# A change to a kernel

A Trainium2 kernel in Tile. Each change is traced through the code before it is run; then its result is given, and at the end why.

## The inputs

From the reference program:

~~~python
D_MODEL = 1024
BATCH = 1
SEQ = 2048
DEPTH = 2
GRID_W = 64
CTX_LEN = 256
EPS = 1e-6
NEG_INF = -1e30
f32 = jnp.float32
SSD_HEADS = 16
SSD_HEAD_DIM = 64
SSD_GROUPS = 2
SSD_STATE = 128
SSD_CONV = 5
SSD_CHUNK = 128
SSD_INNER = SSD_HEADS * SSD_HEAD_DIM
SSD_BC = SSD_GROUPS * SSD_STATE
SSD_XBC = SSD_INNER + 2 * SSD_BC
ATT_HEADS = 16
ATT_KV_HEADS = 4
ATT_HEAD_DIM = 64
WINDOW = 128
ATT_BLOCK = 128
ROPE_THETA = 10000.0
ATT_Q = ATT_HEADS * ATT_HEAD_DIM
ATT_KV = 2 * ATT_KV_HEADS * ATT_HEAD_DIM
EVEN_SPLITS = [SSD_INNER,
               SSD_INNER + SSD_XBC,
               SSD_INNER + SSD_XBC + 2 * SSD_HEADS,
               SSD_INNER + SSD_XBC + 2 * SSD_HEADS + ATT_Q,
               SSD_INNER + SSD_XBC + 2 * SSD_HEADS + ATT_Q + ATT_KV]
EVEN_IN = SSD_INNER + SSD_XBC + 2 * SSD_HEADS + ATT_Q + ATT_KV + ATT_Q
EVEN_OUT = SSD_INNER + ATT_Q
S5_WIDTH = 1024
S5_GROUP_CH = 16
S5_GROUPS = S5_WIDTH // S5_GROUP_CH
S5_STATE = 64
N_ODD = DEPTH // 2
~~~

The reference program's inputs, by name, type and shape:

~~~text
x: float32 [1, 2048, 1024]
c: float32 [1, 1024]
ctx: float32 [1, 256, 1024]
c_ctx: float32 [1024]
e_norm_w: float32 [1, 1024]
e_ada_w: float32 [1, 1024, 3072]
e_ada_b: float32 [1, 3072]
e_w_in: float32 [1, 1024, 5152]
e_conv_w: float32 [1, 5, 1536]
e_conv_b: float32 [1, 1536]
e_dt_bias: float32 [1, 2, 16]
e_a_log: float32 [1, 2, 16]
e_d_skip: float32 [1, 16]
e_ssd_norm_w: float32 [1, 1024]
e_sink: float32 [1, 16]
e_w_out: float32 [1, 2048, 1024]
o_norm_w: float32 [1, 1024]
o_ada_w: float32 [1, 1024, 3072]
o_ada_b: float32 [1, 3072]
o_w_in: float32 [1, 1024, 2048]
o_lam_re: float32 [1, 2, 64, 64]
o_lam_im: float32 [1, 2, 64, 64]
o_log_step: float32 [1, 2, 64]
o_b_re: float32 [1, 64, 64, 16]
o_b_im: float32 [1, 64, 64, 16]
o_c_re: float32 [1, 64, 16, 64]
o_c_im: float32 [1, 64, 16, 64]
o_d_skip: float32 [1, 1024]
o_glu_w: float32 [1, 1024, 1024]
o_glu_b: float32 [1, 1024]
o_w_out: float32 [1, 1024, 1024]
final_norm_w: float32 [1024]
~~~

## The kernel

This version passes the check below. Parts that the changes do not touch are left out, as marked.

~~~python
import numpy as np
from contextlib import ExitStack
import concourse.bass as bass
import concourse.tile as tile
from concourse import mybir
F32 = mybir.dt.float32
F32R = mybir.dt.float32r
BF = mybir.dt.bfloat16
I32 = mybir.dt.int32
AF = mybir.ActivationFunctionType
ALU = mybir.AluOpType
AX = mybir.AxisListType
PSUM = bass.MemoryType.PSUM
# ... lines 14 to 19 stand in the diff
NT = L // P
EPS = 1e-6
NH = 16
TT = 768
NEG = -1e30
def dap(t, off, dims):
    return bass.AP(tensor=t.tensor, offset=t.offset + off, ap=[list(d) for d in dims])
class Proj:
    def __init__(self, net, w, ld, xp, wp, pp, wb=3, lead=0.1):
        self.wb, self.lead = wb, lead
        self.net, self.w_d, self.ld, self.xp, self.wp, self.pp = net, w, ld, xp, wp, pp
        self.X = {}
    def feat(self, *a, **k):
        return Feat(self, *a, **k)
    def tok(self, *a, **k):
# ... lines 35 to 41 stand in the diff
        def load():
            for ch in todo[:2]:
                if ch not in rows:
                    rows[ch] = prep(ch)
        def builds():
            while True:
# ... lines 48 to 51 left out
                ch = todo.pop(0)
# ... lines 53 to 67 stand in the diff
                yield blk.cost
        for n, blk in enumerate(S[:K]):
            blk.end()
            if hook:
                hook(n)
        for n, blk in enumerate(S):
# ... lines 74 to 84 left out
            last = n + 1 < len(S) and S[n + 1].chunks != blk.chunks
            for ci, ch in enumerate(blk.chunks):
                while ch not in self.X:
                    next(bg)
                for _ in blk.chunk(ci, ch):
                    next(bg)
                if last:
                    del self.X[ch]
                yield blk.cost
# ... lines 94 to 104 stand in the diff
        for k in range(8):
            self.pj.net.mm3(ps[0:self.M], wh[:, k, :], wl[:, k, :], xh[:, k, :], xl[:, k, :], k == 0, k == 7)
            yield
        self.evac(ci, ps)
    def end(self):
# ... lines 110 to 114 left out
        pj = self.pj
# ... lines 116 to 118 left out
        xh, xl = self.pj.X[ch]
        for t in range(2):
            ps = self.pj.pp.tile([P, 256], F32, tag="mm", name="mm", bufs=2)
# ... lines 122 to 127 left out
class Net:
    def __init__(self, tc, ins, outs, dbg=None):
        self.tc, self.nc, self.i, self.o, self.dbg = tc, tc.nc, ins, outs, dbg or {}
        self.due, self.st, self.done = [], [], set()
    def scr(self, name, shape, dt=F32):
        if name in self.dbg:
            return self.dbg[name]
        return self.tc.dram_tile(shape, dt, name=name)[:]
    def pool(self, name, **kw):
        return self.tc.tile_pool(name=name, reuse_waits="tile", **kw)
    def rsqrt(self, pool, v, n, tag):
# ... lines 139 to 144 left out
        for _ in range(3):
# ... lines 146 to 148 left out
            nc.vector.tensor_tensor(y, y, t, ALU.mult)
# ... lines 150 to 162 stand in the diff
        mm = self.nc.tensor.matmul
        mm(ps, lhsT=ah, rhs=bh, start=first, stop=False)
        mm(ps, lhsT=ah, rhs=bl, start=False, stop=False)
        mm(ps, lhsT=al, rhs=bh, start=False, stop=last)
# ... lines 167 to 172 left out
            self.ident = c.tile([P, P], F32, name="ident")
# ... lines 174 to 181 left out
    def scratch(self):
# ... lines 183 to 207 left out
        self.gin_d = s("gin_d", [64, P, 512])
# ... lines 209 to 230 stand in the diff
    def modrow(self, tile_, l, m, p, c0=0, n=D):
        self.nc.sync.dma_start(tile_, dap(self.mod_d, ((0 if l == "e" else 6) + m * 3 + p) * D + c0, [[0, P], [1, n]]))
        return tile_
    def load_rows(self, x, src):
        for (r0, sr) in (src if isinstance(src, list) else [(0, src)]):
            self.nc.sync.dma_start(x[r0:r0 + sr.shape[0], :], sr)
    def row_scale(self, pool, xs, out, junk=None):
# ... lines 238 to 245 left out
    def x_load(self, pool, src):
        x = pool.tile([P, D], F32, name="xin", bufs=4)
        self.load_rows(x, src)
        return x
# ... lines 250 to 267 stand in the diff
                if j == 0:
                    yield
            nc.scalar.activation(xh[:, k:k + 2, :], xm, AF.Copy)
            self.lo(nc.vector, xl[:, k:k + 2, :], xm, xh[:, k:k + 2, :])
            yield
        out.append((xh, xl))
    def even_in(self):
        nc, i, tc = self.nc, self.i, self.tc
        with ExitStack() as st:
# ... lines 277 to 284 left out
            def xsrc(t):
                return i["ctx"][t * P:(t + 1) * P, :] if t < 2 else i["x"][(t - 2) * P:(t - 1) * P, :]
            T4 = lambda tag: sp.tile([P, D], F32, tag=tag, name=tag, bufs=2)
            rst = cp.tile([P, NT], F32, name="rst")
            x0 = []
            for t in range(6):
# ... lines 291 to 308 stand in the diff
                for kk in range(2):
                    nc.tensor.transpose(pt[:, kk, :], br[:, kk * P:(kk + 1) * P], self.ident)
                for m in range(2):
# ... lines 312 to 335 stand in the diff
                return t
# ... lines 337 to 340 left out
            tri_x = cp.tile([P, P], F32, name="trix")
# ... lines 342 to 352 stand in the diff
            scl = self.modrow(cp.tile([P, D], F32, name="scl"), "e", 0, 1)
            nwr = T4("y")
            nc.sync.dma_start(nwr, dap(i["e_norm_w"], 0, [[0, P], [1, D]]))
            nc.vector.scalar_tensor_tensor(scl, scl, 1.0, nwr, op0=ALU.add, op1=ALU.mult)
            dtb = row("dtb", i["e_dt_bias"], 32)
# ... lines 358 to 365 stand in the diff
            pj = Proj(self, w_in, 5152, xp, wp, pp)
            thr = lambda th: range(3 * th, 3 * th + 3)
            def silu_out(ps, out):
                tz = vp.tile([P, 256], F32, tag="tz", name="tz")
                nc.scalar.activation(tz, ps, AF.Tanh, scale=0.5)
                nc.vector.scalar_tensor_tensor(out, tz, 1.0, ps, op0=ALU.add, op1=ALU.mult)
            def conv_block(th, b):
# ... lines 373 to 384 left out
                def evac(ci, ps):
                    if ci == 0:
                        R = o["R"] = vp.tile([P, 904], F32, name="cR")
# ... lines 388 to 394 left out
                    nc.scalar.activation(o["R"][:, put(ci):put(ci) + 256], ps, AF.Copy)
                def conv():
                    R = o["R"]
                    if th < 2:
# ... lines 399 to 409 stand in the diff
                    nc.vector.scalar_tensor_tensor(tg[:, :n], tg[:, :n], 1.0, acc[:, :n], op0=ALU.add, op1=ALU.mult)
# ... lines 411 to 417 left out
                            ps = pp.tile([P, 4, P], F32, tag="tp", name="tp", bufs=2)
                            for q in range(m):
                                nc.tensor.transpose(ps[:, q, :], tg[:, (q0 + q) * P:(q0 + q + 1) * P], self.ident)
                            ev = vp.tile([P, 4, P], F32, tag="cE", name="cE")
# ... lines 422 to 433 left out
                            self._zt = vp.tile([P, 2, 256], F32, tag="cE", name="zt")
# ... lines 435 to 450 left out
                        self._zt = vp.tile([P, 2, 256], F32, tag="cE", name="zt")
# ... lines 452 to 460 left out
            def sequence():
# ... lines 462 to 466 left out
                return S
            def dtblk(th):
                dT = [None]
                def evac(ci, ps):
# ... lines 471 to 477 stand in the diff
            def stream1():
                yield from pj.stream(sequence(), prep, hook)
            FW = 2.0
            def stream2():
                Q = []
                for c in range(NT):
                    yield ("wait", ("xbc", 0 if c < 5 else 1 if c < 11 else 2))
                    st = {}
                    for q in range(4):
                        self.ssd_fa(c, q, st)
                        Q.append((c, q, st))
                        if len(Q) > 2:
                            self.ssd_fb(*Q.pop(0))
                        yield FW
                for x in Q:
                    self.ssd_fb(*x)
                    yield FW
                for c in (1, 0) + tuple(range(17, 1, -1)):
                    if c > 1:
                        yield ("wait", ("z", c // 6))
                    for _ in self.ssd_ba(c):
                        yield 1
                yield ("wait", ("z", 0))
                for c in (1, 0):
                    self.ssd_gt()
                    self.ssd_gate(c, None)
                    yield 2
# ... lines 505 to 511 stand in the diff
        self.due.append((self.clk + us, fn))
    def tick(self, us):
        self.clk += us
        while True:
# ... lines 516 to 520 left out
            x[1]()
# ... lines 522 to 529 stand in the diff
        while x in self.st and x[2] > 0:
            if x[3] is not None:
                if self.pe < x[3][1] if x[3][0] == "until" else x[3] not in self.done:
# ... lines 533 to 547 left out
        while x in self.st:
            x[2] = 1.0
            self.turn(x)
    def merge(self, main):
        for y in main:
# ... lines 553 to 559 stand in the diff
        while self.st:
# ... lines 561 to 564 left out
    def dt_part(self, th, dT, dtb, ab, tri_x, ones):
        nc, vp, pp = self.nc, self.vp, self.pp
        c0 = th * 6
        ps = pp.tile([P, 6, 32], F32, tag="tp", name="tp", bufs=2)
# ... lines 569 to 571 left out
        T = lambda n: vp.tile(sh, F32, name=n, bufs=1)
        dt = self.s_dt[:, c0:c0 + 6, :]
        bc = lambda r: r[:, None, :].to_broadcast(sh)
        V = nc.vector
# ... lines 576 to 579 left out
        V.tensor_scalar(s, e, 2.0, None, op0=ALU.add)
# ... lines 581 to 588 left out
        V.tensor_scalar(v, v, 0.0, None, op0=ALU.max)
        V.scalar_tensor_tensor(dt, u, 2.0, v, op0=ALU.mult, op1=ALU.add)
# ... lines 591 to 593 left out
            pf = pp.tile([P, 6, 32], F32, tag="mm", name="mm", bufs=2)
            nc.tensor.matmul(pf[:, :, 0:16], lhsT=self.maskU, rhs=v[:, :, 0:16], start=True, stop=True)
            nc.tensor.matmul(pf[:, :, 16:32], lhsT=tri_x, rhs=v[:, :, 16:32], start=True, stop=True)
            pt = pp.tile([P, 6, 32], F32, tag="tp", name="tp", bufs=2)
# ... lines 598 to 613 left out
                pr = pp.tile([P, 4, P], F32, tag="tp", name="tp", bufs=2)
# ... lines 615 to 620 left out
        nc, sp = self.nc, self.sp
        tk = slice(c * P, (c + 1) * P)
        xs = sp.tile([P, D], F32, name="xs", bufs=2)
# ... lines 624 to 630 left out
        nc, sp = self.nc, self.sp
        xw = sp.tile([P, D], F32, tag="xw", name="xw", bufs=2)
# ... lines 633 to 645 left out
        ps = self.pp.tile([P, 512], F32, tag="s3", name="st", bufs=3)
        nc.tensor.matmul(ps, lhsT=bt[:, g * P:(g + 1) * P], rhs=xw[:, gs], start=True, stop=True)
# ... lines 648 to 654 left out
        nc, pp = self.nc, self.pp
        ps = pp.tile([P, 512], F32, tag="s3", name="off", bufs=3)
        nc.tensor.matmul(ps, lhsT=ct[:, g, :], rhs=self.hst[d][:, g * 512:g * 512 + 512], start=True, stop=True)
# ... lines 658 to 661 left out
        nc, sp, pp = self.nc, self.sp, self.pp
        V, G = nc.vector, nc.gpsimd
# ... lines 664 to 677 left out
        cU, cL = st["c"]
# ... lines 679 to 681 left out
        rb = sp.tile(sh, F32, name="rb", bufs=2)
        nc.sync.dma_start(rf, dap(self.prow_d, (c * 32 + h0) * P, [[0, P], [P, 4], [1, P]]))
        nc.sync.dma_start(rb, dap(self.prow_d, (c * 32 + 16 + h0) * P, [[0, P], [P, 4], [1, P]]))
        col = lambda a, d: a[:, c, d * 16 + h0:d * 16 + h0 + 4][:, :, None].to_broadcast(sh)
# ... lines 686 to 699 left out
        nc, sp, pp = self.nc, self.sp, self.pp
        xs, ct, bt = st["l"]
# ... lines 702 to 704 left out
            st["py"] = pp.tile([P, 8, 64], F32, tag="yd", name="yd")
        py = st["py"]
# ... lines 707 to 721 left out
    def ssd_ba(self, c):
        nc, sp = self.nc, self.sp
        xs, ct, bt = self.ssd_load(c)
# ... lines 725 to 727 left out
        xw = self.ssd_xw(1, c, xs)
        h = self.ssd_decay(1, c)
        yield
        for g in range(2):
            gs = slice(g * 512, g * 512 + 512)
            if self.hst[1] is not None:
                t = sp.tile([P, 512], F32, tag="yt", name="yt", bufs=2)
                self.ssd_off(1, c, g, ct, t)
                nc.vector.tensor_tensor(y[:, gs], y[:, gs], t, ALU.add)
# ... lines 737 to 744 stand in the diff
            nc.sync.dma_start(self.yp_d[tk, :], y)
# ... lines 746 to 748 left out
    def ssd_gate(self, c, y):
        nc, sp = self.nc, self.sp
# ... lines 751 to 754 left out
        z = sp.tile([P, D], F32, tag="xw", name="z", bufs=2)
# ... lines 756 to 762 left out
        nc.scalar.activation(z, z, AF.Copy, scale=r)
        self.gz = c, z
    def ssd_gt(self):
        if self.gz is None:
            return
        nc, (c, z) = self.nc, self.gz
        self.gz = None
        for hb in range(2):
            ps = self.pp.tile([P, 4, P], F32, tag="tp", name="tp", bufs=2)
            for k in range(4):
                kk = hb * 4 + k
                nc.tensor.transpose(ps[:, k, :], z[:, kk * P:(kk + 1) * P], self.ident)
            ev = self.sp.tile([P, 4, P], F32, tag="yt", name="yev", bufs=2)
            nc.vector.tensor_tensor(ev, ps, self.nwc[:, hb * 4:hb * 4 + 4, None].to_broadcast([P, 4, P]), ALU.mult)
            nc.sync.dma_start(dap(self.ysT_d, hb * 4 * P * L + c * P, [[L, P], [P * L, 4], [1, P]]), ev)
    def attention(self):
        nc, i, tc = self.nc, self.i, self.tc
        V, G, A, T = nc.vector, nc.gpsimd, nc.scalar, nc.tensor
# ... lines 781 to 792 stand in the diff
            sink = cp.tile([P, NH], F32, name="sink")
# ... lines 794 to 819 stand in the diff
                return x
            def kprep(kt):
                x = raw(self.k_d, kt, 2, "kraw")
                s0 = slot(kt) * P
                for par in range(2):
                    src = x[par * 64:par * 64 + 64]
                    for half in range(2):
                        hs = slice(half * 64, half * 64 + 64)
                        kh = K1[hs, par::2, s0:s0 + P]
# ... lines 829 to 848 stand in the diff
                return dict(q=qprep(qt), nm=wk.tile([P, NH], F32, name="nm"), sm=wk.tile([P, NH], F32, name="sm"),
                            o=wk.tile([P, 8, P], F32, name="o"))
            def band(qt):
                if qt < 2:
# ... lines 853 to 862 left out
                ps = pp.tile([P, 1024], F32, tag="S", name="S", bufs=2)
# ... lines 864 to 894 left out
            def tr(Ps, j):
                pt = pp.tile([P, 4, P], F32, tag="pt", name="pt", bufs=2)
                for n, h4 in enumerate((0, 2, 1, 3)):
                    T.transpose(pt[:, n, :], Ps[h4][:, j * P:(j + 1) * P], self.ident)
                th = wk.tile([P, 4, P], F32R, name="th", bufs=LAG + 1 + HOLD)
                tl = wk.tile([P, 4, P], F32R, name="tl", bufs=LAG + 1 + HOLD)
                A.activation(th, pt, AF.Copy)
# ... lines 902 to 910 stand in the diff
                lo = wk.tile([64, 512], F32, name="olo", bufs=1)
                A.activation(lo, pv[64:128, :], AF.Copy)
                V.tensor_copy(hi, pv[0:64, :])
                for par in range(2):
                    cs = slice(par * 256, par * 256 + 256)
                    G.tensor_tensor(d["o"][par * 64:par * 64 + 64, 2 * hk:2 * hk + 2, :].rearrange("p a b -> p (a b)"),
                                    hi[:, cs], lo[:, cs], ALU.add)
            def finish(qt):
# ... lines 919 to 925 left out
                def rest():
                    pr = pp.tile([P, 4, P], F32, tag="pt", name="fx", bufs=2)
                    T.transpose(pr[0:NH, 0, :], r, self.ident)
# ... lines 929 to 958 stand in the diff
                        (qt, hk), Pp = prev
                        kts = band(qt) + [0, 1]
# ... lines 961 to 981 left out
            LAG, HOLD = 2, 1
            def pv_step(x):
                d, qt, hk, kt, hl, first, last = x
                if first:
                    d["pv"] = pp.tile([P, 512], F32, tag="pv", name="pv", bufs=1)
                pvm(d["pv"], kt, hk, hl, first, last)
                if last:
                    pv_out(qt, hk, d["pv"])
                    if hk == 3:
                        finish(qt)
            pieces = [("e", 2, q) for q in range(4)] + [("o", p_, q) for p_ in range(3) for q in range(4)]
            def ada_load():
                if not pieces:
# ... lines 995 to 1007 stand in the diff
                (l, p_, q), w, b, n = z
                ps = pp.tile([P, 512], F32, tag="f", name="af", bufs=1)[:, 0:64]
                self.ada(ps, lambda k: w[:, k, :])
# ... lines 1011 to 1015 left out
            def half_proj():
# ... lines 1017 to 1034 stand in the diff
                    X = xprep(0)
                    z = None
                    for t in range(NT):
                        if z:
                            ada_mm(z)
                            yield 1.5
                        z = ada_load() if t + 1 < NT else None
                        xh, xl = X
                        if t + 1 < NT:
                            X = xprep(t + 1)
                        ps = pp.tile([P, 512], F32, tag="f", name="f", bufs=1)
# ... lines 1046 to 1056 stand in the diff
        self.gen = self.add(self.s5_gen(self.right.enter_context), GEN, 18 * 10.4 + 21 + 2 * 62)
        self.merge(self.late_main())
        self.left.close()
        self.right.close()
    def late_main(self):
        self.rows = ExitStack()
# ... lines 1063 to 1065 left out
        yield from self.odd_proj()
        self.rows.close()
        yield from self.glu()
# ... lines 1069 to 1076 stand in the diff
        gate = self.modrow(ww.tile([P, D], F32, name="gate3"), "e", 1, 2)
        def xprep(t):
            x = wk.tile([P, 8, P], F32, name="x3", bufs=1)
            nc.sync.dma_start(x, dap(self.att_d, t * P, [[L, P], [P * L, 8], [1, P]]))
            xh = wk.tile([P, 8, P], F32R, name="x3h")
            xl = wk.tile([P, 8, P], F32R, name="x3l")
# ... lines 1083 to 1085 left out
        X = xprep(0)
        W = []
# ... lines 1088 to 1098 left out
        for t in range(NT):
# ... lines 1100 to 1104 left out
            if t + 1 < NT:
                X = xprep(t + 1)
# ... lines 1107 to 1129 left out
    def s5_gen(self, e):
        nc, i = self.nc, self.i
        V, G, A, T = nc.vector, nc.gpsimd, nc.scalar, nc.tensor
# ... lines 1133 to 1135 left out
        cp = e(self.pool("g_c", bufs=1, side="right"))
        wk = e(self.pool("g_w", bufs=2, side="right"))
        pp = e(self.pool("g_p", bufs=2, space=PSUM, side="right"))
        sc = [wk.tile([64, 8, P], F32, tag="O", name="g64", bufs=4) for _ in range(2)]
        lr, li, dt, ang, mag, a, b, ki, sn, cs, ar, ai, nr, den, cr, ci = [sc[n // 8][:, n % 8, :] for n in range(16)]
# ... lines 1141 to 1143 left out
        ls = cp.tile([64, 2], F32, name="ls")
# ... lines 1145 to 1189 left out
        ps = pp.tile([P, 4, 64], F32, tag="gp", name="gp")
# ... lines 1191 to 1222 left out
        C = cp.tile([P, 2, 32, 16], F32, name="C")
# ... lines 1224 to 1252 left out
        NB = 2
# ... lines 1254 to 1339 left out
    def odd_proj(self):
        nc, i = self.nc, self.i
        V, G, A, T = nc.vector, nc.gpsimd, nc.scalar, nc.tensor
        e = self.left.enter_context
        xt = e(self.pool("o1t", bufs=1))
        wp = e(self.pool("o1w", bufs=3))
        vp = e(self.pool("o1v", bufs=2))
        pp = e(self.pool("o1p", bufs=1, space=PSUM))
        xp = self.rp
        cp = e(self.pool("o1c", bufs=1))
        pj = Proj(self, i["o_w_in"], 2048, xt, wp, pp, 2, 2.0)
        rst = cp.tile([P, 16], F32, name="rst")
        scl = self.modrow(cp.tile([P, D], F32, name="scl"), "o", 0, 1)
        shr = self.modrow(cp.tile([P, D], F32, name="shr"), "o", 0, 0)
# ... lines 1354 to 1387 left out
                tz = vp.tile([P, 256], F32, name="tz")
# ... lines 1389 to 1394 left out
        S = [ublk(ch, b) for ch in parts[:3] for b in range(8)] + [gblk(ch, b) for ch in (parts[2], parts[1], parts[3]) for b in range(8)]
# ... lines 1396 to 1407 left out
    def s5_in(self, e):
        nc = self.nc
        V, G, A, T = nc.vector, nc.gpsimd, nc.scalar, nc.tensor
# ... lines 1411 to 1449 left out
    def s5_scan(self):
        V, NJ = self.nc.vector, 144
        def slots(k):
            return k, (15 - k if k < 16 else 159 - k)
        def hv(Bu, k, swap=False):
            f, b = slots(k)
            base = Bu[:, 0, 0, :, 0]
            W = NJ + 1
# ... lines 1458 to 1486 left out
    def s5_out(self, e):
        nc = self.nc
        V, G, A, T = nc.vector, nc.gpsimd, nc.scalar, nc.tensor
# ... lines 1490 to 1492 left out
        wk = e(self.pool("s5w", bufs=4, side="right"))
        pp = e(self.pool("s5q", bufs=4, space=PSUM, side="right"))
# ... lines 1495 to 1503 left out
        ld = [load(g) for g in range(3)]
# ... lines 1505 to 1511 left out
            hs = wk.tile([P, 2, P], F32, name="hs", bufs=3)
# ... lines 1513 to 1533 left out
        R = []
# ... lines 1535 to 1545 left out
        V, G, A, T = nc.vector, nc.gpsimd, nc.scalar, nc.tensor
# ... lines 1547 to 1670 left out
    cos, sin = np.cos(ang.astype(f)), np.sin(ang.astype(f))
# ... lines 1672 to 1697 left out
~~~

## The check

Each version is built for the chip and then run in the instruction-level simulator with its race detector on. The run must end, and the outputs must be finite and agree with the reference within bounds. A version can fail by a data race, a semaphore race, a deadlock, NaN or inf, wrong values, a read of memory that it has not written, or a refusal by the build. The simulator fills memory that was never written with NaN and refuses most reads of bytes that still belong to an earlier tile. Tile gives a tile its slot at its first write; tiles of one tag take their slots in the order in which the code first writes them, while other ready work may be reordered; a deadlock over slots is found when the kernel is built.

## Change 1, to the kernel above

~~~diff
--- before.py
+++ after.py
@@ -14,6 +14,9 @@
 P = 128
 D = 1024
 GEN = 217.0
+LEAD = 0.0
+CTX = 5
+SSD_END, SSD_SLOW = 30.0, 0.8
 IN_SPAN, OUT_SPAN = 40.0, 240.0
 LC, LX = 256, 2048
 L = LC + LX
@@ -35,7 +38,10 @@
         return Tok(self, *a, **k)
     def build(self, rows, ch):
         out = []
-        yield from self.net.xT_chunk(self.xp, self.pp, *rows, 3, out)
+        if callable(rows):
+            yield from rows(out)
+        else:
+            yield from self.net.xT_chunk(self.xp, self.pp, *rows, 3, out)
         self.X[ch] = out[0]
     def stream(self, S, prep, hook=None):
         rows, todo, ahead = {}, list(S[0].chunks), None
@@ -53,15 +59,15 @@
                 yield from self.build(rows.pop(ch), ch)
                 load()
         bg = builds()
-        K = self.wb
-        for blk in S[:K]:
+        K, small = self.wb, S[0].M < P
+        for blk in S[:K + small]:
             blk.begin()
         for ci, ch in enumerate(S[0].chunks):
             while ch not in self.X:
                 next(bg)
                 yield self.lead
             for n, blk in enumerate(S[:K]):
-                if ci + 1 == len(S[0].chunks) and n == 1:
+                if not small and ci + 1 == len(S[0].chunks) and n == 1:
                     S[K].begin()
                 for _ in blk.chunk(ci, ch):
                     next(bg)
@@ -94,11 +100,12 @@
             blk.end()
 class Feat:
     cost = 2.6
-    def __init__(self, pj, col, evac, end=None, M=P, chunks=(0, 1, 2)):
-        self.pj, self.col, self.evac, self.fin, self.M, self.chunks = pj, col, evac, end, M, chunks
+    def __init__(self, pj, col, evac, end=None, M=P, chunks=(0, 1, 2), to=None):
+        self.pj, self.col, self.evac, self.fin, self.M, self.chunks, self.to = pj, col, evac, end, M, chunks, to
     def begin(self):
         pj = self.pj
-        self.w = pj.net.weight(pj.wp, dap(pj.w_d, self.col, [[pj.ld, P], [P * pj.ld, 8], [1, self.M]]), [P, 8, self.M], "w", pj.wb)
+        self.w = pj.net.weight(pj.wp, dap(pj.w_d, self.col, [[pj.ld, P], [P * pj.ld, 8], [1, self.M]]), [P, 8, self.M], "w", pj.wb,
+                               to=self.to)
     def chunk(self, ci, ch):
         (wh, wl), (xh, xl) = self.w, self.pj.X[ch]
         ps = self.pj.pp.tile([P, 256], F32, tag="mm", name="mm", bufs=2)
@@ -150,13 +157,14 @@
         return y
     def lo(self, eng, out, x, hi):
         eng.tensor_tensor(out, x, hi.bitcast(F32), ALU.subtract)
-    def weight(self, pool, src, shape, tag, bufs, dma=None):
+    def weight(self, pool, src, shape, tag, bufs, dma=None, to=None):
         nc = self.nc
         w = pool.tile(shape, F32, tag=tag, name=tag, bufs=2)
         (dma or nc.sync).dma_start(w, src)
-        wh = pool.tile(shape, F32R, tag=tag + "h", name=tag + "h", bufs=bufs)
+        pool, bufs, th, tl = to or (pool, bufs, tag + "h", tag + "l")
+        wh = pool.tile(shape, F32R, tag=th, name=tag + "h", bufs=bufs)
         nc.scalar.activation(wh, w, AF.Copy)
-        wl = pool.tile(shape, F32R, tag=tag + "l", name=tag + "l", bufs=bufs)
+        wl = pool.tile(shape, F32R, tag=tl, name=tag + "l", bufs=bufs)
         self.lo(nc.gpsimd, wl, w, wh)
         return wh, wl
     def mm3(self, ps, ah, al, bh, bl, first=True, last=True):
@@ -209,22 +217,32 @@
         self.lag_d = s("lag_d", [64, 16, 496])
     def silu_c(self, c):
         nc, i = self.nc, self.i
-        cv = c.tile([P, 8, 2], F32, name="cv")
-        nc.sync.dma_start(cv[:, :, 0:1], dap(i["c"], 0, [[1, P], [P, 8], [1, 1]]))
-        nc.sync.dma_start(cv[:, :, 1:2], dap(i["c_ctx"], 0, [[1, P], [P, 8], [1, 1]]))
+        self.sv = c.tile([P, 8, 32], F32, name="cvs")
+        raw = self.sv.rearrange("p a b -> p (a b)")[0:104, 0:P]
+        r0 = 0
+        for n, m in (("e_conv_w", 60), ("e_conv_b", 12), ("e_ssd_norm_w", 8), ("e_norm_w", 8), ("c", 8), ("c_ctx", 8)):
+            nc.sync.dma_start(raw[r0:r0 + m], dap(i[n], 0, [[P, m], [1, P]]))
+            r0 += m
+        vec = c.tile([P, 104], F32, name="vecs")
+        with self.pool("condp", bufs=1, space=PSUM) as pp:
+            pt = pp.tile([P, 104], F32, name="cvp")
+            nc.tensor.transpose(pt, raw, self.ident[0:104, 0:104])
+            nc.vector.tensor_copy(vec, pt)
+        self.cw, self.cbv, self.nwc, self.nwe = vec[:, 0:60], vec[:, 60:72], vec[:, 72:80], vec[:, 80:88]
+        cv = vec[:, 88:104].rearrange("p (m k) -> p k m", m=2)
         th = c.tile([P, 8, 2], F32, name="cvt")
         nc.scalar.activation(th, cv, AF.Tanh, scale=0.5)
-        self.sv = c.tile([P, 8, 32], F32, name="cvs")
         nc.vector.memset(self.sv, 0.0)
         nc.vector.scalar_tensor_tensor(th, th, 1.0, cv, op0=ALU.add, op1=ALU.mult)
         nc.vector.tensor_scalar(self.sv[:, :, 0:2], th, 0.5, None, op0=ALU.mult)
-    def ada(self, ps, w):
+    def ada(self, ps, w, between=lambda: None):
         n = ps.shape[-1]
         for k in range(8):
             wk = w(k)
             for j in range(4):
                 self.nc.tensor.matmul(ps[32 * j:32 * j + 32, :], lhsT=self.sv[:, k, :], rhs=wk[:, j * n:(j + 1) * n],
                                       start=k == 0, stop=k == 7, tile_position=(0, 32 * j))
+            between()
     def modcol(self, tile_, l, m, p):
         self.nc.sync.dma_start(tile_, dap(self.mod_d, ((0 if l == "e" else 6) + m * 3 + p) * D, [[1, P], [P, 8]]))
         return tile_
@@ -250,18 +268,40 @@
     def x_mod(self, x, r, scale, shift, eng):
         self.nc.vector.scalar_tensor_tensor(x, x, r, scale, op0=ALU.mult, op1=ALU.mult)
         eng.tensor_tensor(x, x, shift, ALU.add)
+    def xT_tiles(self, pool, width, bufs):
+        return tuple(pool.tile([P, 8, width], F32R, tag="xT", name=n, bufs=2 * bufs) for n in ("xTh", "xTl"))
+    def xT_put(self, ps, xt, k, j):
+        for t, x in enumerate(xt):
+            self.nc.tensor.transpose(ps[:, j, t * P:(t + 1) * P], x[:, (k + j) * P:(k + j + 1) * P], self.ident)
+    def xT_raw(self, pp, xt, raw):
+        for k in range(0, 8, 2):
+            ps = pp.tile([P, 2, len(xt) * P], F32, tag="tp", name="tp", bufs=2)
+            for j in range(2):
+                self.xT_put(ps, xt, k, j)
+            self.nc.scalar.activation(raw(k), ps, AF.Copy)
+            yield
+    def xT_mod(self, pool, raw, mod, bufs, out):
+        nc = self.nc
+        xh, xl = self.xT_tiles(pool, 256, bufs)
+        for k in range(0, 8, 2):
+            xm = mod[2]()
+            for j in range(2):
+                nc.vector.tensor_scalar(xm[:, j], raw(k)[:, j], mod[0][:, k + j:k + j + 1],
+                                        mod[1][:, k + j:k + j + 1], op0=ALU.mult, op1=ALU.add)
+            nc.scalar.activation(xh[:, k:k + 2, :], xm, AF.Copy)
+            self.lo(nc.gpsimd if k % 4 else nc.vector, xl[:, k:k + 2, :], xm, xh[:, k:k + 2, :])
+            yield
+        out.append((xh, xl))
     def xT_chunk(self, pool, pp, xt, mod, bufs, out):
         nc = self.nc
         width = len(xt) * P
-        xh = pool.tile([P, 8, width], F32R, name="xTh", bufs=bufs)
-        xl = pool.tile([P, 8, width], F32R, name="xTl", bufs=bufs)
+        xh, xl = self.xT_tiles(pool, width, bufs)
         for k in range(0, 8, 2):
             ps = xm = pp.tile([P, 2, width], F32, tag="tp", name="tp", bufs=2)
             if mod:
                 xm = mod[2]()
             for j in range(2):
-                for t, x in enumerate(xt):
-                    nc.tensor.transpose(ps[:, j, t * P:(t + 1) * P], x[:, (k + j) * P:(k + j + 1) * P], self.ident)
+                self.xT_put(ps, xt, k, j)
                 if mod:
                     nc.vector.tensor_scalar(xm[:, j], ps[:, j], mod[0][:, k + j:k + j + 1], mod[1][:, k + j:k + j + 1],
                                             op0=ALU.mult, op1=ALU.add)
@@ -291,18 +331,35 @@
                 x0.append(T4("y") if t < 2 else xp.tile([P, D], F32, name="xin", bufs=4))
                 self.load_rows(x0[t], xsrc(t))
             self.row_scale(xp, x0, rst[:, 0:6], junk=lambda: vp.tile([P, 896], F32, tag="cT", name="cT", bufs=2).bitcast(BF)[:, 0:D])
+            raw = []
+            def raw_tile(ch):
+                if ch < 2:
+                    x = xp.tile([P, 8, 256], F32, tag="xT", name="xraw", bufs=6)
+                    return lambda k: x[:, k:k + 2, :]
+                xs = [T4(t).rearrange("p (k t) -> p k t", k=4) for t in ("xw", "h")]
+                return lambda k: xs[k // 4][:, k % 4:k % 4 + 2, :]
+            def raws():
+                for ch in range(3):
+                    x = x0[2 * ch:2 * ch + 2]
+                    for t in range(2):
+                        nc.scalar.activation(x[t], x[t], AF.Copy, scale=rst[:, 2 * ch + t:2 * ch + t + 1])
+                    raw.append(raw_tile(ch))
+                    yield from self.xT_raw(pp, x, raw[ch])
+            rg = raws()
             mod = cp.tile([P, 2, 2, 8], F32, name="mod")
-            nw = cp.tile([P, 8], F32, name="nwe")
-            nc.sync.dma_start(nw, dap(i["e_norm_w"], 0, [[1, P], [P, 8]]))
             for p in (1, 0):
                 br = vp.tile([P, 256], F32, tag="tz", name="adab")
                 nc.sync.dma_start(br, dap(i["e_ada_b"], p * D, [[256, 4], [0, 32], [1, 256]]))
                 def wt(k):
-                    w = T4(("xs", "xw", "h")[(k + p) % 3])
+                    n = 8 * (1 - p) + k
+                    if 6 <= n < 12:
+                        w = wp.tile([P, D], F32, tag=("wh", "wl")[n % 2], name="adaw", bufs=3)
+                    else:
+                        w = T4(("xs", "xw", "h")[n % 3] if n < 6 else ("xs", "y")[n // 14])
                     nc.sync.dma_start(w, i["e_ada_w"][k * P:(k + 1) * P, p * D:(p + 1) * D])
                     return w
                 ps = pp.tile([P, 512], F32, tag="s3", name="adap", bufs=3)[:, 0:256]
-                self.ada(ps, wt)
+                self.ada(ps, wt, lambda: next(rg, None))
                 nc.vector.tensor_tensor(br, ps, br, ALU.add)
                 nc.sync.dma_start(dap(self.mod_d, p * D, [[256, 4], [1, 256]]), br[0:P:32])
                 pt = pp.tile([P, 2, P], F32, tag="tp", name="tp", bufs=2)
@@ -312,24 +369,27 @@
                     o = mod[:, m, 1 - p].rearrange("p (j k) -> p j k", k=2)
                     src = pt.rearrange("p k (j c) -> p j k c", c=32)[:, :, :, m]
                     if p:
-                        nc.vector.scalar_tensor_tensor(o, src, 1.0, nw.rearrange("p (j k) -> p j k", k=2), op0=ALU.add, op1=ALU.mult)
+                        nc.vector.scalar_tensor_tensor(o, src, 1.0, self.nwe.rearrange("p (j k) -> p j k", k=2), op0=ALU.add, op1=ALU.mult)
                     else:
                         nc.vector.tensor_copy(o, src)
+            for _ in rg:
+                pass
             def stats(th):
                 self.row_scale(xp, [(lambda t=t: self.x_load(xp, xsrc(6 * th + t))) for t in range(6)], rst[:, 6 * th:6 * th + 6])
             def prep(ch):
-                x = x0[2 * ch:2 * ch + 2] if 2 * ch < len(x0) else [self.x_load(xp, xsrc(2 * ch + t)) for t in range(2)]
-                cols = ch == 0 or bool(x0)
-                if ch == 2:
-                    x0.clear()
+                m = 0 if ch else 1
+                cols = mod[:, m, 0], mod[:, m, 1], lambda: vp.tile([P, 2, 256], F32, tag="cE", name="xTm")
+                if raw:
+                    z = raw.pop(0)
+                    return lambda out: self.xT_mod(xp, z, cols, 3, out)
+                x = [self.x_load(xp, xsrc(2 * ch + t)) for t in range(2)]
                 for t in range(2):
                     r = rst[:, 2 * ch + t:2 * ch + t + 1]
-                    if cols:
+                    if ch:
+                        self.x_mod(x[t], r, scl, shr, nc.gpsimd)
+                    else:
                         nc.scalar.activation(x[t], x[t], AF.Copy, scale=r)
-                    else:
-                        self.x_mod(x[t], r, scl, shr, nc.gpsimd)
-                m = 0 if ch else 1
-                return x, (mod[:, m, 0], mod[:, m, 1], lambda: vp.tile([P, 2, 256], F32, tag="cE", name="xTm")) if cols else None
+                return x, None if ch else cols
             def row(name, src, n):
                 t = cp.tile([P, n], F32, name=name)
                 nc.sync.dma_start(t, dap(src, 0, [[0, P], [1, n]]))
@@ -342,11 +402,7 @@
             nc.sync.dma_start(tri_x, i["k_upx"])
             ones = cp.tile([P, P], F32, name="ones")
             nc.vector.memset(ones, 1.0)
-            cw = cp.tile([P, 12, 5], F32, name="cw")
-            for j in range(5):
-                nc.sync.dma_start(cw[:, :, j:j + 1], dap(i["e_conv_w"], j * 1536, [[1, P], [P, 12], [1, 1]]))
-            cbv = cp.tile([P, 12], F32, name="cbv")
-            nc.sync.dma_start(cbv, dap(i["e_conv_b"], 0, [[1, P], [P, 12]]))
+            cw, cbv = self.cw, self.cbv
             nc.vector.tensor_scalar(cw, cw, 0.5, None, op0=ALU.mult)
             nc.vector.tensor_scalar(cbv, cbv, 0.5, None, op0=ALU.mult)
             shr = self.modrow(cp.tile([P, D], F32, name="shr"), "e", 0, 0)
@@ -358,8 +414,6 @@
             ab = row("ab", i["e_a_log"], 32)
             nc.scalar.activation(ab, ab, AF.Exp)
             self.dskip = row("dskip", i["e_d_skip"], NH)
-            self.nwc = cp.tile([P, 8], F32, name="nwc")
-            nc.sync.dma_start(self.nwc, dap(i["e_ssd_norm_w"], 0, [[1, P], [P, 8]]))
             s_dt, s_nP, s_de, s_yo, s_cd = [cp.tile([P, NT, 32], F32, name=n) for n in ("s_dt", "s_P", "s_de", "s_yo", "s_cd")]
             self.s_dt, self.s_P, self.s_de, self.s_yo, self.s_cd = s_dt, s_nP, s_de, s_yo, s_cd
             self.hst = {0: None, 1: None}
@@ -399,11 +453,10 @@
                         nc.sync.dma_start(self.carry_d[th, b], R[:, end - 130:end])
                     acc = vp.tile([P, 896], F32, name="cA", bufs=1)
                     for (s, m, q) in segs:
-                        nc.vector.tensor_scalar(acc[:, q:q + m], R[:, s:s + m], cw[:, b, 0:1], cbv[:, b:b + 1],
-                                                op0=ALU.mult, op1=ALU.add)
+                        nc.scalar.activation(acc[:, q:q + m], R[:, s:s + m], AF.Identity, bias=cbv[:, b:b + 1], scale=cw[:, b:b + 1])
                     for j in range(1, 5):
                         for (s, m, q) in segs:
-                            nc.vector.scalar_tensor_tensor(acc[:, q:q + m], R[:, s + j:s + j + m], cw[:, b, j:j + 1],
+                            nc.vector.scalar_tensor_tensor(acc[:, q:q + m], R[:, s + j:s + j + m], cw[:, 12 * j + b:12 * j + b + 1],
                                                            acc[:, q:q + m], op0=ALU.mult, op1=ALU.add)
                     tg = vp.tile([P, 896], F32, tag="cT", name="cT", bufs=2)
                     nc.scalar.activation(tg[:, :n], acc[:, :n], AF.Tanh)
@@ -471,7 +524,8 @@
                     if ci == 0:
                         dT[0] = vp.tile([P, 896], F32, tag="cT", name="dT")[0:32, 0:TT]
                     nc.scalar.activation(dT[0][:, ci * 256:ci * 256 + 256], ps[0:32, :], AF.Copy)
-                return pj.feat(2560, evac, lambda: self.after(5.0, lambda: self.dt_part(th, dT[0], dtb, ab, tri_x, ones)), M=32, chunks=thr(th))
+                return pj.feat(2560, evac, lambda: self.after(5.0, lambda: self.dt_part(th, dT[0], dtb, ab, tri_x, ones)), M=32, chunks=thr(th),
+                               to=(vp, 2, "tz", "tz") if th else (sp, 1, "cU", "cL"))
             def hook(n):
                 if n in (1, 14):
                     stats(n // 13 + 1)
@@ -505,7 +559,7 @@
                 self.ssd_gt()
             net = self
             self.gz = None
-            self.add(stream2(), 74 * FW + 76, 3 * (13 * 7.8 + 3 * 5 * 5.2 + 18 * 7.8))
+            self.add(stream2(), 74 * FW + 76, 3 * (13 * 7.8 + 3 * 5 * 5.2 + 18 * 7.8) - SSD_END, (("xbc", 2), SSD_SLOW))
             self.merge(stream1())
     clk = pe = 0.0
     def after(self, us, fn):
@@ -522,8 +576,8 @@
     def flush(self):
         while self.due:
             self.tick(1.0)
-    def add(self, g, n, span):
-        x = [g, n, 0.0, None, span]
+    def add(self, g, n, span, slow=(None, 1.0)):
+        x = [g, n, 0.0, None, span, slow]
         self.st.append(x)
         return x
     def turn(self, x):
@@ -553,7 +607,7 @@
             self.tick(y)
             self.pe += y
             for x in list(self.st):
-                x[2] += y * (max(x[1], 0) / x[4] if x[4] > 0 else 9.0)
+                x[2] += y * (max(x[1], 0) / x[4] if x[4] > 0 else 9.0) * (x[5][1] if x[5][0] not in self.done else 1.0)
                 x[4] -= y
                 self.turn(x)
         self.flush()
@@ -737,8 +791,8 @@
             self.ssd_state(1, g, h, xw, bt)
             if g == 0:
                 yield
-                self.ssd_gt()
         yield
+        self.ssd_gt()
         if "y_d" in self.dbg:
             nc.sync.dma_start(self.dbg["y_d"][tk, :], y)
         if c < 2:
@@ -781,12 +835,15 @@
         RING = 6
         with ExitStack() as st:
             e = st.enter_context
+            hp = e(self.pool("e2h", bufs=2))
             cp = e(self.pool("e2c", bufs=1))
             wk = e(self.pool("e2w", bufs=2))
+            kp = e(self.pool("e2k", bufs=1))
+            qp = e(self.pool("e2q", bufs=2))
             pp = e(self.pool("e2p", bufs=1, space=PSUM))
             identb = cp.tile([P, P], BF, name="identb")
             V.tensor_copy(identb, self.ident)
-            maskf = wk.tile([P, 2, P], F32, tag="qraw", name="maskf")
+            maskf = qp.tile([P, 2, P], F32, tag="qraw", name="maskf")
             nc.sync.dma_start(maskf, i["k_band"].rearrange("p (a b) -> p a b", a=2))
             maskb = cp.tile([P, 2, P], BF, name="maskb")
             V.tensor_copy(maskb, maskf)
@@ -794,26 +851,27 @@
             nc.sync.dma_start(sink, dap(i["e_sink"], 0, [[0, P], [1, NH]]))
             nsink = cp.tile([P, NH], F32, name="nsink")
             V.tensor_scalar(nsink, sink, -1.0, None, op0=ALU.mult)
-            K1 = cp.tile([P, 4, (RING + 2) * P], F32R, name="K1")
-            KL = cp.tile([P, 4, (RING + 2) * P], F32R, name="KL")
+            K1 = kp.tile([P, 4, (RING + 2) * P], F32R, name="K1")
+            KL = kp.tile([P, 4, (RING + 2) * P], F32R, name="KL")
             VV = {}
             def slot(kt):
                 return RING + kt if kt < 2 else (kt - 2) % RING
             def rope(x, xs_, kt, n):
                 t0 = (kt - 2) * P
-                cs = wk.tile([P, P], F32, name="cos", bufs=2)
-                sn = wk.tile([P, P], F32, name="sin", bufs=2)
+                cs = qp.tile([P, P], F32, name="cos", bufs=2)
+                sn = qp.tile([P, P], F32, name="sin", bufs=2)
                 nc.sync.dma_start(cs, i["k_cos"][:, t0:t0 + P])
                 nc.sync.dma_start(sn, i["k_sin"][:, t0:t0 + P])
                 b = lambda t: t[:, None, :].to_broadcast([P, n, P])
-                G.tensor_tensor(x, x, b(cs), ALU.mult)
-                G.tensor_tensor(xs_, xs_, b(sn), ALU.mult)
-                G.tensor_tensor(x, x, xs_, ALU.add)
+                E = V if kt < 4 else G
+                E.tensor_tensor(x, x, b(cs), ALU.mult)
+                E.tensor_tensor(xs_, xs_, b(sn), ALU.mult)
+                E.tensor_tensor(x, x, xs_, ALU.add)
             def raw(src, kt, n, tag):
-                x = wk.tile([P, n, P], F32, tag=tag, name=tag)
+                x = qp.tile([P, n, P], F32, tag=tag, name=tag)
                 nc.sync.dma_start(x, dap(src, kt * P, [[L, P], [P * L, n], [1, P]]))
                 if kt >= 2:
-                    y = wk.tile([P, n, P], F32, tag=tag + "s", name=tag + "s")
+                    y = qp.tile([P, n, P], F32, tag=tag + "s", name=tag + "s")
                     for h in range(4):
                         nc.sync.dma_start(y[h * 32:h * 32 + 32], dap(src, kt * P + (h ^ 1) * 32 * L, [[L, 32], [P * L, n], [1, P]]))
                     rope(x, y, kt, n)
@@ -829,20 +887,20 @@
                         A.activation(kh, src, AF.Copy)
                     for half in range(2):
                         hs = slice(half * 64, half * 64 + 64)
-                        self.lo(G, KL[hs, par::2, s0:s0 + P], src, K1[par * 64:par * 64 + 64, par::2, s0:s0 + P])
-                v = wk.tile([P, 4, 64], F32, name="vraw")
+                        self.lo(V if kt < 4 else G, KL[hs, par::2, s0:s0 + P], src, K1[par * 64:par * 64 + 64, par::2, s0:s0 + P])
+                v = qp.tile([P, 4, 64], F32, name="vraw")
                 nc.sync.dma_start(v, self.v_d[kt * P:(kt + 1) * P, :].rearrange("p (a b) -> p a b", a=4))
-                vv = (cp if kt < 2 else wk).tile([P, 4, P], F32R, name=f"vv{kt}" if kt < 2 else "vv", bufs=1 if kt < 2 else 5)
+                vv = qp.tile([P, 4, P], F32R, name=f"vv{kt}" if kt < 2 else "vv", bufs=1 if kt < 2 else 5)
                 A.activation(vv[:, :, 0:64], v, AF.Copy)
                 self.lo(G, vv[:, :, 64:128], v, vv[:, :, 0:64])
                 VV[kt] = vv
             def qprep(qt):
                 x = raw(self.q_d, qt, 8, "qraw")
-                sA = wk.tile([P, 8, P], F32R, name="sA")
-                sB = wk.tile([P, 8, P], F32R, name="sB")
+                sA = qp.tile([P, 8, P], F32R, name="sA")
+                sB = qp.tile([P, 8, P], F32R, name="sB")
                 for s_, hs, ls in ((sA, slice(0, 64), slice(64, 128)), (sB, slice(64, 128), slice(0, 64))):
                     A.activation(s_[hs], x[hs], AF.Copy)
-                    self.lo(G, s_[ls], x[hs], s_[hs])
+                    self.lo(V if qt < 4 else G, s_[ls], x[hs], s_[hs])
                 return sA, sB
             st_ = {}
             def tile_start(qt):
@@ -902,9 +960,8 @@
                 V.tensor_tensor(tl, pt, th.bitcast(F32), ALU.subtract)
                 return th, tl
             def pvm(pv, kt, hk, hl, first, last):
-                lv = VV[kt][:, hk, :]
-                T.matmul(pv, lhsT=lv, rhs=hl[0].rearrange("p a b -> p (a b)"), start=first, stop=False)
-                T.matmul(pv, lhsT=lv, rhs=hl[1].rearrange("p a b -> p (a b)"), start=False, stop=last)
+                for x, t in enumerate(hl):
+                    T.matmul(pv, lhsT=VV[kt][:, hk, :], rhs=t.rearrange("p a b -> p (a b)"), start=first and x == 0, stop=last and x == 1)
             def pv_out(qt, hk, pv):
                 d = st_[qt]
                 hi = wk.tile([64, 512], F32, name="ohi", bufs=1)
@@ -929,30 +986,26 @@
                     rs = wk.tile([NH, P], F32, name="rs_")
                     V.tensor_scalar(rs, pr[0:NH, 0, :], 0.5, None, op0=ALU.mult)
                     nc.sync.dma_start(self.rr_d[qt], rs)
-                    rb = wk.tile([P, 8, P], F32, tag="qraws", name="rb_")
+                    rb = qp.tile([P, 8, P], F32, tag="qraws", name="rb_")
                     for par in range(2):
                         nc.sync.dma_start(rb[par * 64:par * 64 + 64], dap(self.rr_d, (qt * NH + par) * P, [[0, 64], [2 * P, 8], [1, P]]))
-                    g = wk.tile([P, 8, P], F32, tag="qraw", name="gt")
+                    g = qp.tile([P, 8, P], F32, tag="qraw", name="gt")
                     nc.sync.dma_start(g, dap(self.g_d, qt * P, [[L, P], [P * L, 8], [1, P]]))
                     G.tensor_tensor(g, g, rb, ALU.mult)
                     G.tensor_tensor(d["o"], d["o"], g, ALU.mult)
                     nc.sync.dma_start(dap(self.att_d, qt * P, [[L, P], [P * L, 8], [1, P]]), d["o"])
                 self.after(4.0, rest)
             def main():
-                st_[0] = tile_start(0)
-                kprep(0)
-                kprep(1)
                 prev = None
                 pend = []
                 since = [9]
-                units = [(qt, hk) for qt in range(NT) for hk in range(4)] + [None]
+                units = [(qt, hk) for qt in ORDER for hk in range(4)] + [None]
                 for u in units:
                     if u and u[1] == 0 and 4 <= u[0] + 2 < NT:
                         kprep(u[0] + 2)
-                    if u and u[0] == 0 and u[1] in (1, 2):
-                        kprep(u[1] + 1)
-                    if u and u[1] == 1 and u[0] + 1 < NT:
-                        st_[u[0] + 1] = tile_start(u[0] + 1)
+                    if u and u[1] == 1 and u[0] != ORDER[-1]:
+                        q = ORDER[ORDER.index(u[0]) + 1]
+                        st_[q] = tile_start(q)
                     Ps = []
                     n = 0
                     if prev:
@@ -995,13 +1048,13 @@
                     return None
                 l, p_, q = x = pieces.pop(0)
                 c0 = p_ * D + q * 256
-                w = wk.tile([P, 8, 256], F32, name="aw", bufs=1)
+                w = hp.tile([P, 8, 256], F32, name="aw", bufs=1)
                 nc.sync.dma_start(w, dap(i[l + "_ada_w"], c0, [[3 * D, P], [P * 3 * D, 8], [1, 256]]))
-                b = wk.tile([P, 64], F32, name="ab", bufs=1)
+                b = hp.tile([P, 64], F32, name="ab", bufs=1)
                 nc.sync.dma_start(b, dap(i[l + "_ada_b"], c0, [[64, 4], [0, 32], [1, 64]]))
                 n = None
                 if p_ == 1:
-                    n = wk.tile([P, 64], F32, name="an", bufs=1)
+                    n = hp.tile([P, 64], F32, name="an", bufs=1)
                     nc.sync.dma_start(n, dap(i[l + "_norm_w"], q * 256, [[64, 4], [0, 32], [1, 64]]))
                 return x, w, b, n
             def ada_mm(z):
@@ -1017,18 +1070,18 @@
                 for half in range(2):
                     W = []
                     for k in range(8):
-                        w = wk.tile([P, 512], F32, name="w3", bufs=2)
+                        w = hp.tile([P, 512], F32, name="w3", bufs=2)
                         nc.sync.dma_start(w, i["e_w_out"][k * P:(k + 1) * P, half * 512:half * 512 + 512])
-                        wh = cp.tile([P, 512], F32R, name=f"wh{k}")
-                        wl = cp.tile([P, 512], F32R, name=f"wl{k}")
+                        wh = hp.tile([P, 512], F32R, name=f"wh{k}", bufs=1)
+                        wl = hp.tile([P, 512], F32R, name=f"wl{k}", bufs=1)
                         A.activation(wh, w, AF.Copy)
                         self.lo(V, wl, w, wh)
                         W.append((wh, wl))
                     def xprep(t):
-                        x = wk.tile([P, 8, P], F32, name="x3", bufs=1)
+                        x = hp.tile([P, 8, P], F32, name="x3", bufs=1)
                         nc.sync.dma_start(x, dap(self.ysT_d, t * P, [[L, P], [P * L, 8], [1, P]]))
-                        xh = wk.tile([P, 8, P], F32R, name="x3h", bufs=2)
-                        xl = wk.tile([P, 8, P], F32R, name="x3l", bufs=2)
+                        xh = hp.tile([P, 8, P], F32R, name="x3h", bufs=2)
+                        xl = hp.tile([P, 8, P], F32R, name="x3l", bufs=2)
                         A.activation(xh, x, AF.Copy)
                         self.lo(G, xl, x, xh)
                         return xh, xl
@@ -1046,11 +1099,19 @@
                         for k in range(8):
                             self.mm3(ps, xh[:, k, :], xl[:, k, :], W[k][0], W[k][1], k == 0, k == 7)
                             yield 0.65
-                        y = wk.tile([P, 512], F32, name="y3", bufs=1)
+                        y = hp.tile([P, 512], F32, name="y3", bufs=1)
                         V.tensor_copy(y, ps)
                         nc.sync.dma_start(self.part_d[t * P:(t + 1) * P, half * 512:half * 512 + 512], y)
                         yield 0.2
-            self.add(half_proj(), 2 * 18 * 5.4 + 16 * 1.5, 440)
+            ORDER = [q for q in range(2, NT) if q < CTX] + [0, 1] + [q for q in range(2, NT) if q >= CTX]
+            st_[ORDER[0]] = tile_start(ORDER[0])
+            for kt in range(4):
+                kprep(kt)
+            hp_ = half_proj()
+            lead = 0.0
+            while lead < LEAD:
+                lead += next(hp_)
+            self.add(hp_, 2 * 18 * 5.4 + 16 * 1.5 - lead, 460)
             self.merge(main())
     def late(self):
         self.left, self.right = ExitStack(), ExitStack()
@@ -1069,8 +1130,8 @@
     def out_proj(self, e):
         nc, i = self.nc, self.i
         V, G, A, T = nc.vector, nc.gpsimd, nc.scalar, nc.tensor
+        wk = e(self.pool("e3k", bufs=2))
         ww = e(self.pool("e3w", bufs=1))
-        wk = e(self.pool("e3k", bufs=2))
         pp = e(self.pool("e3p", bufs=2, space=PSUM))
         ss = ww.tile([P, NT], F32, name="ss3")
         row = lambda n: self.rp.tile([P, D], F32, tag="xin", name=n, bufs=4)
~~~

### Trace

1. Hunks in order.
 - Constants `LEAD`, `CTX`, `SSD_END`, `SSD_SLOW`.
 - `build`: `rows` may be callable.
 - `stream`: `small` when `S[0].M < P`; one more block begun up front.
 - `Feat`/`weight`: `to` redirects the high and low weight tiles to another pool and tags.
 - `silu_c`: 104 rows DMAed into `sv`'s bytes, one PE transpose in pool `condp`, results in `vec`.
 - `ada`: `between`.
 - `xT_tiles`, `xT_put`, `xT_raw`, `xT_mod`: shared tag `xT`, `2 * bufs` slots.
 - `even_in`: raw transposes woven into `ada`; weights over tags xs, xw, h, wh, wl, y; `prep` rewritten.
 - `cw`, `cbv`, `nwc`, `nwe` become slices of `vec`; the first conv tap moves to ScalarE.
 - `dtblk` passes `to`; `add` gains `slow`; `ssd_gt` is called later.
 - Attention: pools `hp`, `kp`, `qp`; VectorE for low indices; `ORDER`; `pvm` as a loop.
 - `out_proj`: pool order swapped.

2. `silu_c` rows: 60+12+8+8+8+8 = 104. `sv` is [128,8,32], 256 columns flat, so `[0:104, 0:P]` fits. Conv weights were read at `j * 1536`, so row 12j+b is tap j, block b; the consumers use `cw[:, 12 * j + b:...]` and tap 0 uses `cw[:, b:b + 1]`, which agrees. `vec[:, 0:60]`, `60:72`, `72:80`, `80:88` follow the same order. `cv` takes 88:104 as (m k) to k m, so m=0 is `c` and m=1 `c_ctx`, as before.

3. Is the transpose legal, and are its bytes written? The input is [104,128], the identity [104,104], the output [128,104] fp32, 416 bytes in one bank. All 104 rows are DMAed first. The later `memset(self.sv, 0.0)` overwrites the raw rows, a write after read on one tile, which dependency tracking orders behind the transpose. `ident` must be loaded before this; the load and the call of `silu_c` lie in left-out lines. `sv` comes from the same pool `c` and is still read in `attention`, so `vec` lives long enough for `ssd_gt`.

4. `cw` and `cbv` are halved in place once. `nwc` and `nwe` are disjoint columns, unharmed. `AF.Identity` with [P,1] scale and bias computes scale*in+bias, the form the Trainium skill's ScalarE page gives, matching mult then add. `nwc[:, a:b, None]` now indexes a slice; `a[:, c, ...][:, :, None]` in `ssd_fa` shows that form on a slice.

5. Slots in the `ada` loop. n = 0..5 takes xs, xw, h, xs, xw, h: two each, all free. n = 6..11 alternates wh and wl, three each with bufs 3; [P,1024] fp32 equals [P,8,128]. n = 12, 13 takes xs (n=0 and n=3 done). n = 14, 15 takes y, whose two slots hold `x0[0]` and `x0[1]`. Are these free? `between()` runs once per k: calls 1–4 cover chunk 0, 5–8 chunk 1, 9–12 chunk 2. The last reads of `x0[0:2]` come at call 4, before n=14. The y question closes there.

6. At call 9 `raw_tile(2)` takes xw and h twice each; their previous owners (n=1,4,2,5) have been multiplied. These four slots stay held until chunk 2's `xT_mod`. The next xw and h users shown are in stream2, which starts with `yield ("wait", ("xbc", 0 ...))`; that comes after chunk 2's matmuls. No cycle. Indices: `xs[k // 4][:, k % 4:k % 4 + 2, :]`: k=0,2 first tile, k=4,6 second. All four quarters are written before `xT_mod` reads them, since `for _ in rg: pass` drains the generator.

7. PSUM in the weave: `ada` accumulates in tag s3 while transposes use tag tp. Two live tiles never share a bank, so the transposes clear no bits of the open group. Each tp tile is evacuated before the yield.

8. Tag xT, six slots: raw0, raw1, then xh0, xl0, xh1, xl1. Chunk 2 needs two: raw0 is freed after chunk 0's modulation, raw1 after chunk 1's. Three chunks then hold all six, equal to the former 3+3. `raw.pop(0)` pairs with chunks 0, 1, 2 as `todo` pops in order. Later, `raw` is empty and `prep` returns `x, None if ch else cols`, a tuple: chunk 0 is scaled by r then column-modulated, others row-modulated, as formerly. In `xT_mod` GpSimd reads `xm` (vp) and `xh`, both SBUF, so no PSUM operand reaches it.

9. `dtblk` weights: [P,8,32] is 1 KiB, equal to tz [P,256]. For th>0 both slots of tz are held from `begin` until the dt block's last chunk. Could a tz user be emitted between, and wait forever? `sequence()` is left out, but the hook at `n in (1, 14)` with `n // 13 + 1` points to 13 blocks per third: one dt, twelve conv. Conv code uses cR, cA, cT, cE, not tz; `silu_out` belongs to later blocks. `adab` is finished by then. The question closes as far as the printed lines reach.

10. For th=0 the tags are cU and cL in `sp`, one buffer. Those are stream2's, first written after xbc 0. Their other sizes and bufs are left out. In `stream`, with small, blocks 1, 2, 3 occupy the three wp slots and block 0 none; after warm-up the same set is begun as in the old code. If `S[0]` is full width, as `ublk` in `odd_proj` appears to be, `small` is 0.

11. `merge`: `x[5][0] not in self.done` with default `(None, 1.0)` gives 1.0; for stream2 0.8 until done. Pacing only.

12. `ssd_gt` moved: in `ssd_ba(c)` the two xw slots hold z of the previous gate and xw of c. `ssd_gt` now runs after both `ssd_state` calls and still ahead of the end of the body, so z is released before the next z is needed, and `gz` is not overwritten first.

13. `ORDER` = 2,3,4,0,1,5..17. Up front kprep 0..3. Unit (2,0) preps 4; (3,0) 5; (4,0) 6; qt 0 and 1 give 2 and 3, which fail `4 <=`; (5,0) preps 7, (15,0) 17. Each key once. A 128 window needs qt-1..qt+1: qt=2 has 3, qt=4 has 5, qt=5 has 6. Ring: kt 8 overwrites slot 0 (kt 2) at (6,0), last used at qt=3. vv with five slots: at (4,0) 2..6 are live, with (3,3) still pending on 2,3,4; kt 7 replaces 2 only at (5,0). Is context attention affected by k tiles present early? `band` for qt<2 is left out, but formerly qt 0's first unit ran with only 0 and 1 prepared.

14. `st_` chain: started at hk=1 for the successor in `ORDER`. The last, 17, starts none. `ORDER` and `LAG` are assigned before `kprep` and `merge` run. With LEAD 0.0 the loop never steps `hp_`.

15. VectorE `lo` for K and q: both inputs start at `par * 64` or at `hs`, one quadrant; `rope` inputs start at 0. So the hang rule in the Trainium skill's VectorE page has no case here. Tiles moved between pools keep shape and bufs; `pvm` keeps start and stop. The `out_proj` swap changes addresses.

16. Weighing: no fault was found. The riskiest new access is the held tz/cU weight slots, closed by `evac`/`conv` using other tags and by stream2's wait; next, the y slots, closed by the call count in step 5. Unseen lines leave a residue of a space or slot refusal. The forecast is a pass.

Verdict before the run: it passes the check (chance of passing: 83 in 100).

### Result

The version passed the check.

## Why change 1 passed

A near version deadlocked:

~~~text
DeadlockException: Deadlock detected!
Tile cR_594 (needed by I-595, InstMemset from kernel.py::437) is waiting for a slot of tag 'cR' (without tag= or offset=, a tile's tag is its name) of pool 'e1v' (bufs=2); all of that tag's slots are held by cR_536, cR_565.
Tile xin_1992 (needed by I-1993, InstDMACopy from kernel.py::256) is waiting for a slot of tag 'xin' (without tag= or offset=, a tile's tag is its name) of pool 'e1x' (bufs=4); all of that tag's slots are held by xin_1759, xin_1761, xin_1767, xin_1769.
[cut]
~~~

From that version to this one (the hunks that bear on the fault; 10 others are left out):

~~~diff
--- before.py
+++ after.py
@@ -62,6 +60,6 @@
                 load()
         bg = builds()
-        K = self.wb + (S[0].M < P)
-        for blk in S[:K]:
+        K, small = self.wb, S[0].M < P
+        for blk in S[:K + small]:
             blk.begin()
         for ci, ch in enumerate(S[0].chunks):
@@ -70,5 +68,5 @@
                 yield self.lead
             for n, blk in enumerate(S[:K]):
-                if ci + 1 == len(S[0].chunks) and n == K - self.wb + 1:
+                if not small and ci + 1 == len(S[0].chunks) and n == 1:
                     S[K].begin()
                 for _ in blk.chunk(ci, ch):
~~~

The easiest place to break is the warm-up in `stream`. It runs its blocks chunk by chunk, so each conv block opened at chunk 0 keeps its `cR` until it ends. `evac` allocates `o["R"] = vp.tile([P, 904], F32, name="cR")` at `ci == 0`, and the message gives that tag two slots.

The dt block takes no `cR` and, with `to`, no slot of the high and low weight tags, so `S[:K + small]` may begin four blocks. The lines that hold are `K, small = self.wb, S[0].M < P` and `for n, blk in enumerate(S[:K])`: three blocks interleave, the dt block and two convs, so two `cR` are held.

The near version wrote `K = self.wb + (S[0].M < P)`. K became 4 and three convs interleaved. The third needed `cR_594` while `cR_536` and `cR_565` were held; their release lay after all chunks, behind the third conv's own chunk. The message names that wait and its two holders. The `xin_1992` wait is likely a consequence further along the same stall; the message does not link the two.

The rule, slots shared per tag and deadlock found at build, comes from the message and the checker's statement. No program existed, so nothing would reach a chip.

The trace in hindsight. The forecast was right. One step, step 6, is false in a count that does not change the outcome. Step 10 came nearest: it counted weight slots ("blocks 1, 2, 3 occupy the three wp slots and block 0 none"), which recounts correctly for the high and low tags, but never counted `cR`, where two convs in `S[:3]` use two of two slots. Step 16 therefore ranked the tz/cU slots as riskiest and missed this one. Steps 5, 8 and 13 recount correctly. Step 6 does not: `for t in ("xw", "h")` takes one tile of each tag, not two, so chunk 2's raw data holds two slots, not four, as the indexing `xs[k // 4]` shows; its conclusion that no cycle arises stands. Step 9 inferred 13 blocks per third from the hook, steps 3 and 13 rested on left-out loads and `band`, and step 10 on unseen cU and cL sizes. The pass settles those doubts for the simulator; chip behaviour is not run.

To carry over. When a change lets one more block begin early in an interleaved loop, count the slots of every tag a block holds until its end, not only the weight tags, and check whether the begin count and the interleave count are still separate.
